# A change to a kernel

A Trainium2 kernel in raw Bass. Each change is traced through the code before it is run; then its result is given, and at the end why.

## The inputs

From the reference program:

~~~python
D_MODEL = 1024
BATCH = 1
SEQ = 256
DEPTH = 2
N_EVEN = (DEPTH + 1) // 2
N_ODD = DEPTH // 2
D_A = D_MODEL // 2
A_CONV = 3
D_B = D_MODEL // 2
POOL_WINDOWS = (2, 4, 8, 16)
POOL_GROUPS = len(POOL_WINDOWS)
POOL_GC = D_B // POOL_GROUPS
EV_IN = 3 * D_A + D_B
EV_MIX = D_A + D_B
D_C = D_MODEL // 2
HEAD_DIM = 64
H_C = D_C // HEAD_DIM
Q_BLOCK = 128
D_D = D_MODEL // 2
D_CONV = 31
OD_IN = 3 * D_C + H_C + 2 * D_D
OD_MIX = D_C + D_D
D_FF = int(math.ceil((8 * D_MODEL / 3) / 256) * 256)
ALPHA = (2.0 * DEPTH) ** 0.25
BETA = (8.0 * DEPTH) ** -0.25
LN_EPS = 1e-5
ATTN_HEADS = 8
ATTN_WIDTH = ATTN_HEADS * HEAD_DIM
GLA_HEADS = 4
GLA_DK = 64
GLA_DV = 128
GLA_K_WIDTH = GLA_HEADS * GLA_DK
GLA_V_WIDTH = GLA_HEADS * GLA_DV
GLA_GATE_RANK = 16
GLA_TAU = 16.0
GLA_CHUNK = 64
MIX_WIDTH = ATTN_WIDTH + GLA_V_WIDTH
IN_WIDTH = 3 * ATTN_WIDTH + 2 * GLA_K_WIDTH + 2 * GLA_V_WIDTH + GLA_GATE_RANK
D_FF_2 = -(-8 * D_MODEL // (3 * 256)) * 256
ROPE_THETA = 500000.0
def setup_inputs(seed=0):
    out = dict(first_inputs(seed))
    for name, value in second_inputs(seed + 1).items():
        if name != "x":
            out[name + "_2"] = value
    return out
def setup_inputs(seed=0):
    import zlib
    import numpy as np
    out = dict(_drawn_inputs(seed))
    spreads = {}
    factors = {'od_cn_b': 3.993}
    for name, (base, spread) in spreads.items():
        noise = np.random.default_rng([zlib.crc32(name.encode()), seed]).standard_normal(out[name].shape)
        drawn = base * np.exp(spread * noise) if base else spread * noise
        out[name] = __import__('jax').numpy.asarray(drawn.astype(out[name].dtype))
    for name, factor in factors.items():
        out[name] = (out[name] * factor).astype(out[name].dtype)
    return out
~~~

## The kernel

This version passes the check below. Parts that the changes do not touch are left out, as marked.

~~~python
from contextlib import ExitStack
import concourse.bass as bass
from concourse import mybir
ALU = mybir.AluOpType
ACT = mybir.ActivationFunctionType
AX_X = mybir.AxisListType.X
F32 = mybir.dt.float32
F32R = mybir.dt.float32r
I32 = mybir.dt.int32
P = 128
D = 1024
SEQ = 256
NT = SEQ // P
KD = D // P
CH = 512
D_FF = 2816
FC = 256
NC = D_FF // FC
KF = D_FF // P
HALF = D // 2
# ... lines 21 to 25 left out
HD = 64
# ... lines 27 to 41 left out
LAYERS = ("even", "odd", "hyb", "hyb")
# ... lines 43 to 45 left out
COLS = (EV_COLS, OD_COLS, HY_COLS, HY_COLS)
OD_F = 1536
# ... lines 48 to 53 stand in the diff
C_IDENT = 0
C_ONE = C_IDENT + P
# ... lines 56 to 60 left out
C_POOL = C_LEVEL + (len(LEVELS) - 1) * P
C_EYE = C_POOL + len(WINDOWS) * PAD
# ... lines 63 to 69 stand in the diff
LOOP = 3
MOVE_AFTER = {3: NC - 4, 7: NC - 3, 11: NC - 2, 13: NC - 1}
def shape_constants():
    import numpy as np
    c = np.zeros((P, N_CONST), np.float32)
# ... lines 75 to 90 left out
    for n, m in enumerate(LEVELS[1:]):
        blk = i // (2 * m)
        right = i // m % 2
# ... lines 94 to 97 left out
    c[:, C_EYE:C_EYE + 32] = np.tile(np.eye(32), (4, 1))
    return c
def tap_quads(taps):
    import numpy as np
    quads = np.zeros((4 * QUADS, HALF), np.float32)
# ... lines 103 to 108 stand in the diff
    def at(self, layer, i):
        return self.layers.index(layer) * self.per + i + 1
class Chain:
    def __init__(self, eng, sem):
        self.eng, self.sem, self.n = eng, sem, 0
# ... lines 114 to 119 left out
class Unit:
    def __init__(self, u, j=0):
        self.slot = u % N_W
        self.loads = u // N_W + j + 1
        self.n = u + N_W * j
        self.fresh = u < N_W
def blocks_kernel(nc, a, out):
    ctx = ExitStack()
    with ctx:
        top = [1280]
        def place(name, shape, dt, at=None):
            size = 4
            for n in shape[1:]:
                size *= n
            if at is None:
                at = top[0]
                top[0] += (size + 31) // 32 * 32
            return nc.alloc_sbuf_tensor_at(name, list(shape), dt, offset=at), at
        w_hi, _ = place("w_hi", [P, N_W, 2 * CH], F32R)
        w_lo, at_wl = place("w_lo", [P, N_W, 2 * CH], F32R)
        raw, _ = place("raw", [P, N_W, 2 * CH], F32, at_wl)
        x, _ = place("x", [P, NT, D], F32)
        a_hi, at_a = place("a_hi", [P, KD, SEQ], F32R)
        a_lo, _ = place("a_lo", [P, KD, SEQ], F32R)
        h_hi, at_h = place("h_hi", [P, KF, SEQ], F32R)
        h_lo, at_hl = place("h_lo", [P, KF, SEQ], F32R)
        rows, at_rows = place("rows", [P, 3, D], F32)
        nbuf, _ = place("nbuf", [P, D], F32)
        const, _ = place("const", [P, N_CONST], F32)
        pcol, _ = place("pcol", [P, 4, N_ROWS], F32)
        w_up, _ = place("w_up", [4 * RANK, 2, SEQ], F32)
        gate_w, _ = place("gate_w", [P, KD, 32 + GATES], F32R)
        low_w, _ = place("low_w", [P, KD, 2, 2, RANK], F32R)
        fbias, _ = place("fbias", [GATES, 1], F32)
        quads, _ = place("quads", [P, 2, QUADS, 4], F32)
        stat, _ = place("stat", [P, 160], F32)
        silu, at_s = place("silu", [P, 2, NT, FC], F32)
        glu, _ = place("glu", [P, 2, NT, FC], F32)
        turned, at_turned = place("turned", [P, LOOP, 4, 2, NT, 32], F32)
        moved, _ = place("moved", [P, LOOP, 4, 2 * NT, 32], F32)
        qk_moved, _ = place("qk_moved", [P, 4, 2, 4, NT, 32], F32)
# ... lines 161 to 167 stand in the diff
        def scratch(name, shape, slot):
            return place(name, shape, F32, int(at_m + 4096 * slot))[0]
        def late(name, shape, byte):
            return place(name, shape, F32, at_a + byte)[0]
        p_qk = scratch("p_qk", [P, NT, D], 0)
        qT, _ = place("qT", [P, 4, SEQ], F32, at_hl + Y_LO * SEQ * 4)
        kT, _ = place("kT", [P, 4, SEQ], F32, at_h)
        p_v = scratch("p_v", [P, NT, CH], 2)
        y_tok = scratch("y_tok", [P, NT, CH], 6)
        N_PROBS = 4
        probs = late("probs", [P, N_PROBS, 3 * P], 0)
        probsT = late("probsT", [P, 2, 3 * P], 6144)
        o_bias, _ = place("o_bias", [P, HEADS, 3 * P], F32, at_rows + 4 * D)
        cum_rows = nc.dram_tensor("cum_rows", (GATES, SEQ), F32, kind="Internal").ap()
        e_pc = scratch("e_pc", [P, NT, CH], 0)
        e_cT = scratch("e_cT", [P, 4, SEQ], 0)
        e_m = scratch("e_m", [P, 4, SEQ], 1)
        w_grp = scratch("w_grp", [P, 4, P], 4)
# ... lines 186 to 191 stand in the diff
        PADT = TAPS - 1
        o_d1 = scratch("o_d1", [P, NT, CH], 3)
        o_d2 = scratch("o_d2", [P, NT, CH], 4)
# ... lines 195 to 206 left out
        o_f, _ = place("o_f", [GATES, 4, SEQ], F32, at_s)
# ... lines 208 to 212 left out
        g_z, _ = place("g_z", [P, 2, SEQ], F32, at_s)
        g_e, _ = place("g_e", [P, 2, SEQ], F32, at_s + 2048)
        g_b, _ = place("g_b", [P, 2, SEQ], F32, at_s + 4096)
        g_lowT, _ = place("g_lowT", [4 * RANK, SEQ], F32, at_s + 6400)
        g_x = scratch("g_x", [P, 2, 2, SEQ], 6)
        g_att, _ = place("g_att", [P, 2 * GLA_H, P], F32, at_h + 4 * SEQ * 4)
        g_far, _ = place("g_far", [P, GLA_H, P], F32, at_hl + (Y_LO + 4) * SEQ * 4)
        ident = const[:, C_IDENT:C_IDENT + P]
# ... lines 221 to 238 left out
        ps = ctx.enter_context(nc.psum_tensor("ps", [P, 8, CH], F32))
        acc, tb = ps[:, 0:4, :], ps[:, 4:8, :]
        IN_BANK = ((0, 2), (1, 3))
# ... lines 242 to 270 left out
        def sem(name):
            return ctx.enter_context(nc.semaphore(name))
# ... lines 273 to 275 left out
        def stage(name, per, layers=None):
# ... lines 277 to 292 stand in the diff
            stage(n, NT, [k for k in bounds if not is_ln[k]]) for n in ("half_squared", "half_gained", "squared"))
        scaled = stage("scaled", NT, bounds)
        spread2 = stage("spread2", NT, [k for k in bounds if pre[k]])
        scaled2 = stage("scaled2", NT, [k for k in bounds if pre[k]])
# ... lines 297 to 303 stand in the diff
        o_gated, o_turned, o_padded = stage("o_gated", 3, [1]), stage("o_turned", 3, [1]), stage("o_padded", 1, [1])
        o_fsum, o_flow, o_fbiased, o_fcum = (stage(n, 1, [1]) for n in ("o_fsum", "o_flow", "o_fbiased", "o_fcum"))
        o_soft = stage("o_soft", 1, [1])
# ... lines 307 to 316 left out
        qk_squared, qk_in, q_joined = stage("qk_squared", 2, hyb), [sem(f"qk_in{s}") for s in range(2)], stage("q_joined", 1, hyb)
# ... lines 318 to 408 left out
        def right(ap, m):
# ... lines 410 to 412 left out
        def level_rows(h):
            return slice(GLA_DK * (h % 2), GLA_DK * (h % 2 + 1)), h // 2
        def kept_at(h, t):
# ... lines 416 to 434 stand in the diff
                for q in range(4):
                    k = slice(2 * q, 2 * q + 2)
                    load(Unit(unit0 + q, j), gate[:, k, c, :], up[:, k, c, :], True)
            def move(l, c):
                r = c % LOOP
                sp.wait_ge(h_turned.sem, h_turned.at(l, c))
                if c >= LOOP:
                    sp.wait_ge(h_low.sem, h_low.at(l, c - LOOP))
                elif l > 0:
                    sp.wait_ge(h_low.sem, h_low.at(l - 1, NC - 1))
# ... lines 445 to 448 left out
            def move_qk(l, part):
                sp.wait_ge(qk_squared.sem, qk_squared.at(l, part))
                for a in range(4):
                    for par in range(2):
                        sp.dma_start(qk_moved[64 * par:64 * (par + 1), a, part, :, :, :].rearrange("p b t j -> p (b t j)"),
                                     qk_square[32 * a:32 * (a + 1), par, :, part, :, :, :].rearrange("p u b t j -> p u (b t j)")
                                     ).then_inc(qk_in[part], 16)
# ... lines 456 to 474 stand in the diff
                    if LAYERS[l] == "hyb" and i in QK_MOVES:
# ... lines 476 to 485 left out
            for t in range(NT):
                for h in range(2):
                    half = slice(CH * h, CH * (h + 1))
                    sp.wait_ge(x_ready.sem, x_ready.at(NB - 1, 2 * t + h))
                    sp.dma_start(out[0, P * t:P * (t + 1), half], x[:, t, half]).then_inc(out_done, 16)
            sp.wait_ge(out_done, 16 * 2 * NT)
        @block.tensor
        def _(pe):
            def three_passes(bank, hi, lo, v, part, first, last):
                wh, wl = w_hi[:, v.slot, part], w_lo[:, v.slot, part]
                nc.tensor.matmul(ps[:, bank, :], hi, wh, start=first, stop=False)
                nc.tensor.matmul(ps[:, bank, :], hi, wl, start=False, stop=False)
                return nc.tensor.matmul(ps[:, bank, :], lo, wh, start=False, stop=last)
# ... lines 499 to 522 left out
            def channel_chunk(l, units, c, free_bank, hook):
                for half in range(2):
                    free_bank(c, half)
                for second in range(2):
                    for q, v in enumerate(units):
                        if not second:
                            pe.wait_ge(w_low, v.n + 1)
                        for half in range(2):
                            o = ps[:, in_bank(l, c)[half], SEQ * second:SEQ * (second + 1)]
                            b = 2 * half + second
                            for i in range(2):
                                k, part = 2 * q + i, slice(CH * i + P * b, CH * i + P * (b + 1))
                                wh, wl = w_hi[:, v.slot, part], w_lo[:, v.slot, part]
                                nc.tensor.matmul(o, wh, a_hi[:, k, :], start=(k == 0), stop=False)
                                nc.tensor.matmul(o, wl, a_hi[:, k, :], start=False, stop=False)
                                mm = nc.tensor.matmul(o, wh, a_lo[:, k, :], start=False, stop=(k == KD - 1))
                            if (second, q, half) == (1, 3, 0):
                                mm.then_inc(acc_done, 1)
                        if second:
                            mm.then_inc(w_used, 1)
                        if q % 2:
                            hook(c, 2 * second + q // 2)
            def spin(n):
# ... lines 546 to 590 stand in the diff
            def first_chunks(l, phase, u0, banks, free_bank, hook):
                kk = 2 * l + (phase == "C")
                for t in range(NT):
                    for c in range(2):
                        free_bank(c, t)
                        for q in range(4):
                            if c == 0 and q % 2 == 0:
                                pe.wait_ge(x_low.sem, x_low.at(kk, 2 * t + q // 2))
# ... lines 599 to 601 left out
                            pe.wait_ge(w_low, v.n + 1)
                            mm = in_unit(v, q, banks[c][t], t)
                            if t == 1:
                                mm.then_inc(w_used, 1)
                            elif q == 3:
                                mm.then_inc(acc_done, 1)
                            if t == 1:
                                hook(c, q)
            def out_units(l, units, t, halves=(0, 1)):
                for i in units:
# ... lines 612 to 614 left out
                    mm = rows_unit(Unit(U_B[l] + i), h_hi[:, k, :], h_lo[:, Y_LO + k, :], i == 0, i == KD - 1, (t,), halves)
# ... lines 616 to 619 left out
            def down(l):
# ... lines 621 to 627 left out
                for t in range(NT - final):
                    for k in range(joint, KF):
# ... lines 630 to 633 left out
                        mm = rows_unit(Unit(U_D[l] + k), h_hi[:, k, :], h_lo[:, k, :], False, k == KF - 1, (t,))
                        if t == 1:
                            mm.then_inc(w_used, 1)
                        elif k == KF - 1:
                            mm.then_inc(acc_done, 1)
                if final:
                    for h in range(2):
                        for k in range(joint, KF):
                            mm = rows_unit(Unit(U_D[l] + k), h_hi[:, k, :], h_lo[:, k, :], False, k == KF - 1, (1,), (h,))
                            if h:
# ... lines 644 to 655 stand in the diff
                    pe.wait_ge(x_ready.sem, x_ready.at(kk - 1, 2 * t + h))
                    for b in range(4):
                        for r in range(2):
                            group = slice(GROUP * r, GROUP * (r + 1))
                            tr = nc.tensor.transpose(tb[:, 2 * h + r, GROUP * b:GROUP * (b + 1)],
                                                     src[group, CH * h + P * b:CH * h + P * (b + 1)], ident[group, group])
                    tr.then_inc(x_turned.sem, 1)
            def turn_blocks(bank, src, col, st):
                for b in range(4):
                    for t in range(NT):
                        for r in range(2):
                            group, at = slice(GROUP * r, GROUP * (r + 1)), GROUP * (2 * b + t)
                            tr = nc.tensor.transpose(tb[:, bank + r, at:at + GROUP], src[group, t, col + P * b:col + P * (b + 1)],
                                                     ident[group, group])
                tr.then_inc(st.sem, 1)
            def turn_y_tile(t, src):
                for b in range(4):
                    for r in range(2):
                        group = slice(GROUP * r, GROUP * (r + 1))
                        tr = nc.tensor.transpose(tb[:, 2 * t + r, GROUP * b:GROUP * (b + 1)], src[group, P * b:P * (b + 1)],
                                                 ident[group, group])
                tr.then_inc(y_turned.sem, 1)
            def turn_tile(bank, src, st):
                for b in range(4):
                    tr = nc.tensor.transpose(ps[:, bank, P * b:P * (b + 1)], src[:, P * b:P * (b + 1)], ident)
                tr.then_inc(st.sem, 1)
            def forget_gates(bank, st):
                pe.wait_ge(tiny_done, 1)
                o = tb[0:32 + GATES, bank, 0:SEQ]
                for k in range(KD):
                    nc.tensor.matmul(o, gate_w[:, k, :], a_hi[:, k, :], start=(k == 0), stop=False)
                    mm = nc.tensor.matmul(o, gate_w[:, k, :], a_lo[:, k, :], start=False, stop=(k == KD - 1))
                mm.then_inc(st.sem, 1)
            def low_rank(l, bank, st):
                pe.wait_ge(tiny_done, 1)
                o = tb[0:2 * RANK, bank, 0:SEQ]
                for k in range(KD):
                    both = low_w[:, k, l - 2, :, :].rearrange("p s r -> p (s r)")
                    nc.tensor.matmul(o, both, a_hi[:, k, :], start=(k == 0), stop=False)
# ... lines 695 to 707 stand in the diff
                    pe.wait_ge(e_pooled.sem, e_pooled.at(0, 0))
                    pe.wait_ge(e_act.sem, e_act.at(0, 3))
                    pe.wait_ge(grp_in, 16)
                    for i in range(2):
                        for g in range(2 * i, 2 * i + 2):
                            mm = nc.tensor.matmul(tb[:, i, SEQ * (g % 2):SEQ * (g % 2 + 1)], w_grp[:, g, :], e_pool[:, g, :],
                                                  start=True, stop=True)
                        mm.then_inc(e_turned.sem, 1)
# ... lines 716 to 724 left out
            def odd_hook(c, q):
                if (c, q) == (0, 2):
                    forget_gates(2, o_fsum)
                if (c, q) == (2, 0):
                    pe.wait_ge(o_gated.sem, o_gated.at(1, 0))
                    for b in range(2):
                        for t in range(NT):
                            tr = nc.tensor.transpose(tb[:, 0, SEQ * b + P * t:SEQ * b + P * (t + 1)],
# ... lines 733 to 954 left out
            def turn_y(l, ready, first, tiles=range(NT)):
                src = g_o if ready is g_normed else o_tok if LAYERS[l] == "odd" else y_tok
                for t in tiles:
                    pe.wait_ge(ready.sem, ready.at(l, t))
                    if LAYERS[l] == "hyb":
                        turn_y_tile(t, src[:, t, :])
                    else:
                        turn_tile(4 + t, src[:, t, :], y_turned)
            for l in every:
# ... lines 964 to 971 stand in the diff
                if l == 0:
                    first_rows(hook)
                else:
                    first_chunks(l, "A", U_A[l], IN_BANK, free_in, hook)
# ... lines 976 to 999 left out
        def _(act):
            chain = Chain(act, act_step)
            fed = [0]
            def half_high(u, i):
# ... lines 1004 to 1013 stand in the diff
                    act.wait_ge(w_used, v.n - N_W + 1)
                nc.scalar.activation(w_hi[:, v.slot, :], raw[:, v.slot, :], ACT.Copy).then_inc(w_high, 1)
# ... lines 1016 to 1019 left out
            def x_split(kk, t):
                for h in range(2):
                    act.wait_ge(x_turned.sem, x_turned.at(kk, 2 * t + h))
                    nc.scalar.activation(as_groups(a_hi[:, 4 * h:4 * h + 4, P * t:P * (t + 1)]), by_group(2 * h),
                                         ACT.Copy).then_inc(x_high.sem, 1)
# ... lines 1025 to 1073 left out
            def chunk_out(l, c, t):
# ... lines 1075 to 1077 left out
                bank, f = acc[:, IN_BANK[c % 2][t], :], ACT.Copy
# ... lines 1079 to 1086 left out
                scale = -SCALE if (LAYERS[l], c) == ("hyb", 1) else 1.0
# ... lines 1088 to 1096 stand in the diff
                if c == 2:
                    for i in range(2):
# ... lines 1099 to 1104 stand in the diff
                                         scale=pcol[:, g, R_PSCALE:R_PSCALE + 1]).then_inc(e_high.sem, 1)
                for i in range(2):
                    act.wait_ge(e_dve.sem, e_dve.at(0, 2 + i))
                    nc.scalar.activation(h_hi[:, 2 * i:2 * i + 2, :], e_y[:, 2 * i:2 * i + 2, :], ACT.Copy).then_inc(e_high.sem, 1)
                feed(U_C[0])
                act.wait_ge(params_in, PARAMS)
                nc.scalar.activation(gate_w[:, :, 0:GATES], tiny_raw[:, :, 0:GATES], ACT.Copy)
                nc.scalar.activation(low_w[:, :, :, 0, :], tiny_raw[:, :, GATES:].rearrange("p k (l r) -> p k l r", l=2),
                                     ACT.Copy).then_inc(tiny_high, 1)
# ... lines 1114 to 1265 left out
            def split_y(l, which):
                for i in which:
                    b, t = y_part(l, i)
                    act.wait_ge(y_turned.sem, y_turned.at(l, i))
                    nc.scalar.activation(y_view(l, h_hi[:, b:b + 4, P * t:P * (t + 1)]), turned_y(l, t),
                                         ACT.Copy).then_inc(y_high.sem, 1)
            def silu_part(l, c, r, t):
# ... lines 1273 to 1275 left out
                nc.scalar.activation(silu[:, FFN_BUF[r], t, :], ps[:, ffn_bank(c, r, t), 0:FC], ACT.Silu).then_inc(silu_done, 1)
            def ffn_split(l, c, r, n):
                act.wait_ge(moved_in[r], n)
# ... lines 1279 to 1294 stand in the diff
                order = [(0, 0), (1, 0), (0, 1), (1, 1)] if l else [(0, 0), (0, 1), (1, 0), (1, 1)]
                order += [(c, t) for c in range(2, NA[l]) for t in range(NT)]
                for c, t in order:
# ... lines 1298 to 1303 left out
                    if l == 0 and (c, t) == (0, 1):
                        act.dma_start(const[:, C_POOL:N_CONST], a["shape_consts"][:, C_POOL:N_CONST]).then_inc(const_in, 16)
# ... lines 1306 to 1359 left out
        def _(dve):
# ... lines 1361 to 1363 left out
            def low(v):
                dve.wait_ge(w_high, v.n + 1)
                V.tensor_tensor(w_lo[:, v.slot, :], raw[:, v.slot, :], w_hi[:, v.slot, :].bitcast(F32), ALU.subtract).then_inc(w_low, 1)
# ... lines 1367 to 1370 left out
            def half_low(u, i):
                if i:
                    dve.wait_ge(w_high, u + 1)
                elif u:
                    dve.wait_ge(left_high, u)
                else:
                    dve.wait_ge(first_high, 1)
# ... lines 1378 to 1388 stand in the diff
                    part = slice(4 * h, 4 * h + 4), slice(P * t, P * (t + 1))
                    V.tensor_tensor(as_groups(a_lo[:, part[0], part[1]]), by_group(2 * h),
                                    as_groups(a_hi[:, part[0], part[1]].bitcast(F32)), ALU.subtract).then_inc(x_low.sem, 1)
            def boundary(k, t, first=0, second=0):
                l, ffn = divmod(k, 2)
                xt = x[:, t, :]
                dve.wait_ge(rows_in, rows_at(k))
                if (k, t) == (NB - 1, 1):
                    dve.wait_ge(half_squared.sem, half_squared.at(k, t))
                else:
# ... lines 1399 to 1404 stand in the diff
                            chain.step(ins)
# ... lines 1406 to 1421 left out
                    for h in range(2):
                        part = slice(CH * h, CH * (h + 1))
# ... lines 1424 to 1454 left out
                else:
# ... lines 1456 to 1465 left out
                    for h in range(2):
                        part = slice(CH * h, CH * (h + 1))
                        if t == 0:
                            V.tensor_scalar(nbuf[:, part], nbuf[:, part], rstd2[:, t:t + 1], None, ALU.mult).then_inc(x_ready.sem, 1)
# ... lines 1470 to 1481 left out
            def even_step(c):
                if c == 1:
                    for i in range(2):
                        dve.wait_ge(e_act.sem, e_act.at(0, i))
# ... lines 1486 to 1491 stand in the diff
                            w = pcol[:, b, R_EVCONV + 2 - tap:R_EVCONV + 3 - tap]
# ... lines 1493 to 1497 left out
                if c == 2:
# ... lines 1499 to 1507 left out
                    chain.step(V.tensor_tensor(e_sA[:, 2:4, 7:W], e_sB[:, 2:4, 7:W], e_sB[:, 2:4, 3:W - 4], ALU.add))
# ... lines 1509 to 1515 stand in the diff
                                                   const[:, C_POOL + PAD * g:C_POOL + PAD * (g + 1)], ALU.mult))
                        chain.step(V.scalar_tensor_tensor(e_pool[:, g, :], sums[g][:, g, PAD:], 1.0 / WINDOWS[g], e_u[:, g, PAD:],
                                                          ALU.mult, ALU.subtract))
                    chain.settle()
                    V.tensor_tensor(e_pool[:, :, 0:PAD], e_edge[:, :, :], e_u[:, :, PAD:2 * PAD], ALU.subtract).then_inc(e_pooled.sem, 1)
            def even_rest():
                for g in range(4):
                    dve.wait_ge(e_high.sem, e_high.at(0, 1 + 2 * (g // 2)))
                    V.scalar_tensor_tensor(h_lo[:, Y_LO + 4 + g, :], tb[:, g // 2, SEQ * (g % 2):SEQ * (g % 2 + 1)],
                                           pcol[:, g, R_PSCALE:R_PSCALE + 1], h_hi[:, 4 + g, :].bitcast(F32),
                                           ALU.mult, ALU.subtract).then_inc(e_low.sem, 1)
# ... lines 1527 to 1546 left out
            def convolve(n):
                for _ in range(min(n, len(taps))):
                    k, b = taps.pop(0)
                    w, src = pcol[:, b, R_DW + k:R_DW + k + 1], o_pad[:, b, k:k + SEQ]
# ... lines 1551 to 1559 left out
            def gate(t):
# ... lines 1561 to 1566 left out
                for i in range(2):
                    part = slice(P * (2 + i), P * (3 + i))
                    four = [u[:, t, part].rearrange("p (g c) -> p g c", g=4).unsqueeze(2).broadcast_to([P, 4, 4, 32])
                            for u in (o_d1, o_d2)]
                    done(V.tensor_tensor(o_rep[i][:, t, :, :, :], four[0], four[1], ALU.mult))
# ... lines 1572 to 1578 stand in the diff
                                        quads[:, i, :, :].rearrange("p q g -> p (q g)").unsqueeze(2).broadcast_to([P, 4 * QUADS, 32]),
                                        ALU.mult).then_inc(o_built.sem, 1)
                    for t in range(NT):
# ... lines 1582 to 1584 left out
                        if t == 0:
                            dve.wait_ge(o_flow.sem, o_flow.at(1, 0))
                            V.tensor_tensor(o_f[:, 0, :], tb[0:GATES, 2, 0:SEQ], o_f[:, 0, :], ALU.add).then_inc(o_fbiased.sem, 1)
# ... lines 1588 to 1594 stand in the diff
                    dve.wait_ge(o_gated.sem, o_gated.at(1, 2))
# ... lines 1596 to 1799 left out
            def split_y(l, which):
                for i in which:
                    b, t = y_part(l, i)
                    tok = slice(P * t, P * (t + 1))
# ... lines 1804 to 1817 left out
            def ffn_split(l, c, r):
                dve.wait_ge(h_high.sem, c + h_high.at(l, 0))
                hi, lo = (u[:, :, :].rearrange("p (c b) (t a j) -> p c (b t) a j", b=2, t=NT, a=4)[:, c, :, :, :]
                          for u in (h_hi, h_lo))
                src = moved[:, r, :, :, :].rearrange("p a f j -> p f a j")
                V.tensor_tensor(lo, src, hi.bitcast(F32), ALU.subtract).then_inc(h_low.sem, 1)
            V.memset(nbuf[:, 0:P + SEQ], 0.0).then_inc(blank_set, 1)
# ... lines 1825 to 1839 stand in the diff
                if l:
# ... lines 1841 to 1958 left out
def kernel(**inputs):
    import concourse.bacc as bacc
    import numpy as np
    from concourse.bass_utils import run_bass_kernel_spmd
    nc = bacc.Bacc("TRN2", target_bir_lowering=False, num_devices=1, dynamic_dma_scratch_size=1024)
# ... lines 1964 to 1969 stand in the diff
    result = run_bass_kernel_spmd(nc, [arrays], core_ids=[0])
    return result.results[0]["out"]
~~~

## The check

Each version is built for the chip and then run in the instruction-level simulator with its race detector on. The run must end, and the outputs must be finite and agree with the reference within bounds. A version can fail by a data race, a semaphore race, a deadlock, NaN or inf, wrong values, a read of memory that it has not written, or a refusal by the build. The simulator fills memory that was never written with NaN and refuses most reads of bytes that still belong to an earlier tile. The race detector takes semaphore waits and drains, with what follows from them, as order. Queue order serves between TensorE's matmuls and transposes, except in the row-tile case below; on another engine it does not order a compute instruction's write after an earlier compute instruction's read, whatever the distance. It also counts as data races, when nothing orders them, two engines on one PSUM bank and 32-partition quadrant, reads included; two matmuls from different row tiles of one tiling mode into one bank and quadrant; and two Pool instructions in which different Q7 cores both read or both write the same 16 partitions, the cores being counted from each operand's start partition. A wait on an engine's compute instruction covers its earlier compute instructions. Most reads of SBUF or PSUM bytes last written under another tensor's name are refused, padding included.

## Change 1, to the kernel above

~~~diff
--- before.py
+++ after.py
@@ -48,6 +48,7 @@
 HY_LOW = 3072
 GROUP = P // 2
 GATES = 8
+COLS_AT = (1, 2, 3, 3, 4, 4, 5, 5)
 TINY = {1: (0, GATES), 2: (GATES, RANK), 3: (GATES + RANK, RANK)}
 TINY_W = GATES + 2 * RANK
 LEVELS = (128, 64, 32, 16, 8, 4, 2, 1)
@@ -63,7 +64,6 @@
 N_CONST = C_EYE + 32
 R_EVCONV, R_PSCALE, R_DW, R_DWB, R_CNG, R_CNB, R_GLAB = 0, 3, 4, 35, 36, 37, 38
 N_ROWS = 39
-PROW = 16 * 7
 PARAMS = 16 * 11
 N_W = 12
 HALVED = 3
@@ -103,6 +103,14 @@
     quads[:TAPS] = taps
     quads = quads.reshape(QUADS, 4, 4, 4, 32).transpose(1, 4, 2, 0, 3)
     return np.ascontiguousarray(quads.reshape(P, 4, 4 * QUADS)[:, 2:].reshape(P, 2 * 4 * QUADS))
+def x_columns(x):
+    import numpy as np
+    return np.ascontiguousarray(x.T.reshape(KD, P, SEQ).transpose(1, 0, 2))
+def param_columns(arrays):
+    import numpy as np
+    rows = np.concatenate([arrays[n].reshape(-1, HALF) for n in (
+        "ev_conv_w", "ev_pool_scale", "od_dw_w", "od_dw_b", "od_cn_g", "od_cn_b", "gla_b_gate_2")])
+    return np.ascontiguousarray(rows.reshape(N_ROWS, 4, P).transpose(2, 1, 0))
 class Stage:
     def __init__(self, sem, per, layers):
         self.sem, self.per, self.layers = sem, per, layers
@@ -161,7 +169,6 @@
         qk_square, _ = place("qk_square", [P, 2, 2, 2, 4, NT, 32], F32, at_turned)
         assert top[0] <= nc.SBUF_PARTITION_SIZE_BYTES, top[0]
         tiny_raw, _ = place("tiny_raw", [P, KD, TINY_W], F32, at_s)
-        prow, _ = place("prow", [N_ROWS, HALF], F32, at_s + 4096)
         squares, _ = place("squares", [P, D], F32, at_s)
         Y_LO = KF - KD
         at_m = at_h + KD * SEQ * 4
@@ -186,6 +193,7 @@
         e_sB = scratch("e_sB", [P, 4, PAD + SEQ], 4.5)
         e_pool = scratch("e_pool", [P, 4, SEQ], 5.75)
         e_y = scratch("e_y", [P, 4, SEQ], 0)
+        x_cols = scratch("x_cols", [P, KD, SEQ], 2)
         e_u, _ = place("e_u", [P, 4, PAD + SEQ], F32, at_h)
         e_sA, _ = place("e_sA", [P, 4, PAD + SEQ], F32, at_hl + Y_LO * SEQ * 4)
         e_edge, _ = place("e_edge", [P, 4, PAD], F32, at_hl + (Y_LO + 5) * SEQ * 4)
@@ -277,16 +285,18 @@
             return Stage(sem(name), per, every if layers is None else layers)
         raw_in = [sem(f"raw_in{i}") for i in range(N_W)]
         x_in = [[sem(f"x_in{t}_{h}") for h in range(2)] for t in range(NT)]
-        const_in, prow_in, params_in, rows_in, out_done = sem("const_in"), sem("prow_in"), sem("params_in"), sem("rows_in"), sem("out_done")
+        ident_in, const_in, pcol_in, params_in, rows_in, out_done = sem("ident_in"), sem("const_in"), sem("pcol_in"), sem("params_in"), sem("rows_in"), sem("out_done")
         w_high, w_low, w_used = sem("w_high"), sem("w_low"), sem("w_used")
         left_in = [sem(f"left_in{u}") for u in range(HALVED)]
+        cols_in = [sem(f"cols_in{u}") for u in range(4)]
+        cols_high, cols_low = sem("cols_high"), sem("cols_low")
         first_high, left_high, left_low, grp_in, blank_set = sem("first_high"), sem("left_high"), sem("left_low"), sem("grp_in"), sem("blank_set")
         acc_done, last_half = sem("acc_done"), sem("last_half")
         a_out = sem("a_out")
         silu_done, glu_done = sem("silu_done"), sem("glu_done")
         h_turned, h_high, h_low = stage("h_turned", NC), stage("h_high", NC), stage("h_low", NC)
         bounds = list(range(NB))
-        x_turned, x_high, x_low = (stage(n, 4, bounds) for n in ("x_turned", "x_high", "x_low"))
+        x_turned, x_high, x_low = (stage(n, 4, bounds[1:]) for n in ("x_turned", "x_high", "x_low"))
         acc_read = stage("acc_read", NT, bounds)
         spread = stage("spread", NT, [k for k in bounds if is_ln[k]])
         half_squared, half_gained, squared = (
@@ -297,7 +307,7 @@
         x_sum = stage("x_sum", NT, [k for k in bounds if pre[k]])
         x_ready = stage("x_ready", 2 * NT, bounds)
         act_step, dve_step, pool_step = sem("act_step"), sem("dve_step"), sem("pool_step")
-        set_up, tiny_high, params_turned, params_out = sem("set_up"), sem("tiny_high"), sem("params_turned"), sem("params_out")
+        set_up, tiny_high = sem("set_up"), sem("tiny_high")
         tiny_done = sem("tiny_done")
         e_turned, e_act, e_dve = stage("e_turned", 3, [0]), stage("e_act", 4, [0]), stage("e_dve", 4, [0])
         e_pooled, e_high, e_low = stage("e_pooled", 1, [0]), stage("e_high", 6, [0]), stage("e_low", 6, [0])
@@ -416,19 +426,14 @@
             return 4 * (h % 2) + 2 * (h // 2) + t
         def far_at(h):
             return 2 * (h % 2) + h // 2
-        prow_rows = (
-            (R_EVCONV, a["ev_conv_w"][0]), (R_PSCALE, a["ev_pool_scale"]), (R_DW, a["od_dw_w"][0]), (R_DWB, a["od_dw_b"]),
-            (R_CNG, a["od_cn_g"]), (R_CNB, a["od_cn_b"]), (R_GLAB, a["gla_b_gate_2"].rearrange("(o l) n -> o (l n)", o=1)))
         block = ctx.enter_context(nc.Block())
         @block.sync
         def _(sp):
-            def load(v, left, right, split, whole=True, between=None):
+            def load(v, left, right, split, whole=True):
                 if not v.fresh:
                     sp.wait_ge(w_used, v.n - N_W + 1)
                 dst = raw[:, v.slot, :].rearrange("p (i h n) -> p i h n", i=2, h=2) if split else raw[:, v.slot, :]
                 sp.dma_start(dst[:, :, 0, :] if split else dst[:, 0:CH], left).then_inc(raw_in[v.slot] if whole else left_in[v.slot], 16)
-                if between:
-                    between()
                 sp.dma_start(dst[:, :, 1, :] if split else dst[:, CH:2 * CH], right).then_inc(raw_in[v.slot], 16)
             def ffn_chunk(l, c, j, unit0):
                 gate, up = w_ffn(l)
@@ -456,19 +461,23 @@
             def load_x(t, h):
                 half = slice(CH * h, CH * (h + 1))
                 sp.dma_start(x[:, t, half], a["x"][0, P * t:P * (t + 1), half]).then_inc(x_in[t][h], 16)
-            load_x(0, 0)
+            def load_cols(u):
+                k = slice(2 * u, 2 * u + 2)
+                sp.dma_start(x_cols[:, k, :], a["x_cols"][:, k, :]).then_inc(cols_in[u], 16)
             for l in every:
                 win = w_in(l).rearrange("(k p) n -> k p n", p=P)
                 for c, col in enumerate(COLS[l]):
                     for q in range(4):
                         load(Unit(U_A[l] + 4 * c + q), win[2 * q, :, col:col + CH], win[2 * q + 1, :, col:col + CH], False,
-                             l > 0 or c > 0 or q >= HALVED, (lambda: load_x(1, 0)) if (l, c, q) == (0, 0, 0) else None)
-                        if (l, c, q) == (0, 0, 1):
-                            load_x(0, 1)
-                            load_x(1, 1)
+                             l > 0 or c > 0 or q >= HALVED)
+                        if (l, c) == (0, 0) and q < HALVED:
+                            load_cols(q + 1)
                         if (l, c, q) == (0, 0, 3):
-                            for row, src in prow_rows:
-                                sp.dma_start(prow[row:row + src.shape[0], :], src).then_inc(prow_in, 16)
+                            sp.dma_start(pcol[:, :, :], a["param_cols"]).then_inc(pcol_in, 16)
+                        if (l, c, q) == (0, 2, 3):
+                            for t in range(NT):
+                                for h in range(2):
+                                    load_x(t, h)
                 wo = w_out(l).rearrange("(k p) n -> k p n", p=P)
                 for i, k in enumerate(out_order(l)):
                     load(Unit(U_B[l] + i), wo[k, :, 0:CH], wo[k, :, CH:D], False)
@@ -546,45 +555,35 @@
                 pe.wait_ge(blank_set, 1)
                 for _ in range(n):
                     nc.tensor.matmul(acc[:, 3, 0:SEQ], nbuf[:, 0:P], nbuf[:, P:P + SEQ], start=True, stop=True)
-            def half_unit(q, i, t):
-                pe.wait_ge(w_low if i else left_low, q + 1)
-                tok, k = slice(P * t, P * (t + 1)), 2 * q + i
-                return three_passes(IN_BANK[0][t], a_hi[:, k, tok], a_lo[:, k, tok], Unit(q), slice(CH * i, CH * (i + 1)),
-                                    k == 0, False)
-            def first_passes():
-                hi, lo, wh, wl = a_hi[:, 0, 0:P], a_lo[:, 0, 0:P], w_hi[:, 0, 0:CH], w_lo[:, 0, 0:CH]
-                bank = ps[:, IN_BANK[0][0], :]
-                pe.wait_ge(first_high, 1)
-                pe.wait_ge(x_high.sem, 1)
-                nc.tensor.matmul(bank, hi, wh, start=True, stop=False)
-                pe.wait_ge(left_low, 1)
-                nc.tensor.matmul(bank, hi, wl, start=False, stop=False)
-                pe.wait_ge(x_low.sem, 1)
-                nc.tensor.matmul(bank, lo, wh, start=False, stop=False)
+            def half_unit(u, i):
+                k, part = 2 * u + i, slice(CH * i, CH * (i + 1))
+                hi, lo = ([s[:, k, P * t:P * (t + 1)] for t in range(NT)] for s in (a_hi, a_lo))
+                wh, wl = w_hi[:, u, part], w_lo[:, u, part]
+                bank = [ps[:, IN_BANK[0][t], :] for t in range(NT)]
+                if i:
+                    pe.wait_ge(w_high, u + 1)
+                elif u:
+                    pe.wait_ge(left_high, u)
+                else:
+                    pe.wait_ge(first_high, 1)
+                pe.wait_ge(cols_high, COLS_AT[k])
+                for t in range(NT):
+                    nc.tensor.matmul(bank[t], hi[t], wh, start=(k == 0), stop=False)
+                pe.wait_ge(w_low if i else left_low, u + 1)
+                for t in range(NT):
+                    nc.tensor.matmul(bank[t], hi[t], wl, start=False, stop=False)
+                pe.wait_ge(cols_low, COLS_AT[k])
+                for t in range(NT):
+                    mm = nc.tensor.matmul(bank[t], lo[t], wh, start=False, stop=False)
+                return mm
             def first_rows(hook):
-                spin(3)
-                turn_half(0, 0)
-                spin(2)
-                turn_half(1, 0)
-                first_passes()
-                pe.wait_ge(x_low.sem, 2)
-                half_unit(0, 0, 1)
-                half_unit(0, 1, 0)
-                half_unit(0, 1, 1).then_inc(w_used, 1)
-                half_unit(1, 0, 0)
-                half_unit(1, 0, 1)
-                turn_half(0, 1)
-                half_unit(1, 1, 0)
-                turn_half(1, 1)
-                half_unit(1, 1, 1).then_inc(w_used, 1)
-                pe.wait_ge(x_low.sem, 3)
-                half_unit(2, 0, 0)
-                pe.wait_ge(x_low.sem, 4)
-                half_unit(2, 0, 1)
-                half_unit(2, 1, 0)
-                half_unit(2, 1, 1).then_inc(w_used, 1)
+                spin(7)
+                for u in range(HALVED):
+                    half_unit(u, 0)
+                    half_unit(u, 1).then_inc(w_used, 1)
                 v = Unit(3)
                 pe.wait_ge(w_low, v.n + 1)
+                pe.wait_ge(cols_low, COLS_AT[KD - 1])
                 in_unit(v, 3, IN_BANK[0][0], 0).then_inc(acc_done, 1)
                 in_unit(v, 3, IN_BANK[0][1], 1).then_inc(w_used, 1)
                 hook(0, 3)
@@ -644,12 +643,6 @@
                                 mm.then_inc(w_used, 1)
                         if h == 0:
                             mm.then_inc(last_half, 1)
-            def turn_half(t, h):
-                pe.wait_ge(const_in, 16)
-                pe.wait_ge(x_in[t][h], 16)
-                for b in range(4):
-                    tr = nc.tensor.transpose(tb[:, 2 * h + t, P * b:P * (b + 1)], x[:, t, CH * h + P * b:CH * h + P * (b + 1)], ident)
-                tr.then_inc(x_turned.sem, 1)
             def turn_x(kk, t):
                 src = nbuf[:, :] if pre[kk - 1] else x[:, t, :]
                 for h in range(2):
@@ -695,13 +688,8 @@
                     mm = nc.tensor.matmul(o, both, a_lo[:, k, :], start=False, stop=(k == KD - 1))
                 mm.then_inc(st.sem, 1)
             def even_hook(c, q):
-                if (c, q) == (1, 3):
-                    pe.wait_ge(prow_in, PROW)
-                    for b in range(4):
-                        tr = nc.tensor.transpose(tb[:, 3, N_ROWS * b:N_ROWS * (b + 1)], prow[:, P * b:P * (b + 1)],
-                                                 ident[0:N_ROWS, 0:N_ROWS])
-                    tr.then_inc(params_turned, 1)
                 if (c, q) == (2, 0):
+                    pe.wait_ge(ident_in, 16)
                     pe.wait_ge(a_out, out_at(0, 0, 1))
                     turn_blocks(0, e_pc, 0, e_turned)
                 if (c, q) == (3, 2):
@@ -964,8 +952,8 @@
                 hook = {"even": even_hook, "odd": odd_hook, "hyb": hyb_hook(l)}[LAYERS[l]]
                 def free_in(c, t):
                     if (l, c) == (0, 3):
-                        pe.wait_ge(params_out, 1)
-                    elif c >= 2:
+                        return
+                    if c >= 2:
                         pe.wait_ge(a_out, out_at(l, c - 2, t))
                     elif l > 0:
                         pe.wait_ge(acc_read.sem, acc_read.at(2 * l - 1, t))
@@ -1004,10 +992,9 @@
                 act.wait_ge(raw_in[u] if i else left_in[u], 16)
                 cols = slice(CH * i, CH * (i + 1))
                 nc.scalar.activation(w_hi[:, u, cols], raw[:, u, cols], ACT.Copy).then_inc(w_high if i else left_high, 1)
-            def first_split(t, h):
-                act.wait_ge(x_turned.sem, 2 * h + t + 1)
-                nc.scalar.activation(a_hi[:, 4 * h:4 * h + 4, P * t:P * (t + 1)],
-                                     tb[:, 2 * h + t, :].rearrange("p (b n) -> p b n", b=4), ACT.Copy).then_inc(x_high.sem, 1)
+            def cols_split(first, last):
+                act.wait_ge(cols_in[first // 2], 16)
+                nc.scalar.activation(a_hi[:, first:last, :], x_cols[:, first:last, :], ACT.Copy).then_inc(cols_high, 1)
             def high(v):
                 act.wait_ge(raw_in[v.slot], v.loads * 32 - (16 if v.slot < HALVED else 0))
                 if not v.fresh:
@@ -1088,9 +1075,6 @@
                 nc.scalar.activation(dst, bank, f, scale=scale).then_inc(a_out, 1)
             def even_step(c):
                 if c == 1:
-                    act.wait_ge(params_turned, 1)
-                    nc.scalar.activation(pcol[:, :, :], tb[:, 3, 0:4 * N_ROWS].rearrange("p (b r) -> p b r", b=4),
-                                         ACT.Copy).then_inc(params_out, 1)
                     act.wait_ge(e_turned.sem, e_turned.at(0, 0))
                     for i in range(2):
                         nc.scalar.activation(in_blocks(e_cT[:, 2 * i:2 * i + 2, :]), blocks(0, i), ACT.Copy).then_inc(e_act.sem, 1)
@@ -1099,6 +1083,7 @@
                         tile_done(act, i, 0, "A", 2)
                         nc.scalar.activation(e_u[:, 2 * i:2 * i + 2, PAD:], by_block(in_bank(0, 2)[i]), ACT.Copy).then_inc(e_act.sem, 1)
             def even_rest():
+                act.wait_ge(pcol_in, 16)
                 for g in range(4):
                     act.wait_ge(e_turned.sem, e_turned.at(0, 1 + g // 2))
                     nc.scalar.activation(h_hi[:, 4 + g, :], tb[:, g // 2, SEQ * (g % 2):SEQ * (g % 2 + 1)], ACT.Copy,
@@ -1279,16 +1264,18 @@
                 dst = h_hi[:, :, :].rearrange("p (c b) (t a j) -> p c (b t) a j", b=2, t=NT, a=4)[:, c, :, :, :]
                 src = moved[:, r, :, :, :].rearrange("p a f j -> p f a j")
                 nc.scalar.activation(dst, src, ACT.Copy).then_inc(h_high.sem, 1)
-            act.dma_start(ident, a["shape_consts"][:, C_IDENT:C_IDENT + P]).then_inc(const_in, 16)
-            first_split(0, 0)
-            first_split(1, 0)
+            act.dma_start(x_cols[:, 0:2, :], a["x_cols"][:, 0:2, :]).then_inc(cols_in[0], 16)
+            act.dma_start(ident, a["shape_consts"][:, C_IDENT:C_IDENT + P]).then_inc(ident_in, 16)
+            cols_split(0, 1)
+            cols_split(1, 2)
             half_high(0, 1)
             half_high(1, 0)
+            cols_split(2, 4)
             half_high(1, 1)
-            first_split(0, 1)
             half_high(2, 0)
-            first_split(1, 1)
+            cols_split(4, 6)
             half_high(2, 1)
+            cols_split(6, 8)
             fed[0] = HALVED
             feed(8)
             for l in every:
@@ -1378,11 +1365,10 @@
                 cols = slice(CH * i, CH * (i + 1))
                 V.tensor_tensor(w_lo[:, u, cols], raw[:, u, cols], w_hi[:, u, cols].bitcast(F32),
                                 ALU.subtract).then_inc(w_low if i else left_low, 1)
-            def first_split(t, h):
-                dve.wait_ge(x_high.sem, 2 * h + t + 1)
-                part = slice(4 * h, 4 * h + 4), slice(P * t, P * (t + 1))
-                V.tensor_tensor(a_lo[:, part[0], part[1]], tb[:, 2 * h + t, :].rearrange("p (b n) -> p b n", b=4),
-                                a_hi[:, part[0], part[1]].bitcast(F32), ALU.subtract).then_inc(x_low.sem, 1)
+            def cols_split(first, last):
+                dve.wait_ge(cols_high, COLS_AT[first])
+                V.tensor_tensor(a_lo[:, first:last, :], x_cols[:, first:last, :], a_hi[:, first:last, :].bitcast(F32),
+                                ALU.subtract).then_inc(cols_low, 1)
             def x_split(kk, t):
                 for h in range(2):
                     dve.wait_ge(x_high.sem, x_high.at(kk, 2 * t + h))
@@ -1399,6 +1385,8 @@
                     tile_done(dve, t, l, "D" if ffn else "B")
                 if is_ln[k]:
                     for h in range(2):
+                        if k == 0:
+                            dve.wait_ge(x_in[t][h], 16)
                         xh = x[:, t, CH * h:CH * (h + 1)]
                         ins = V.scalar_tensor_tensor(xh, xh, ALPHA, acc[:, 2 * t + h, :], ALU.mult, ALU.add)
                         if h == 0:
@@ -1486,6 +1474,7 @@
                         tile_done(dve, i, 0, "A", 1)
                         V.tensor_tensor(e_m[:, 2 * i:2 * i + 2, :], by_block(in_bank(0, 1)[i]), e_cT[:, 2 * i:2 * i + 2, :], ALU.mult).then_inc(e_dve.sem, 1)
                     dve.wait_ge(e_dve.sem, e_dve.at(0, 1))
+                    dve.wait_ge(pcol_in, 16)
                     for tap in range(3):
                         chain.settle()
                         for b in range(4):
@@ -1509,7 +1498,7 @@
                     chain.settle()
                     chain.step(V.tensor_tensor(e_sB[:, 3, 15:W], e_sA[:, 3, 15:W], e_sA[:, 3, 7:W - 8], ALU.add))
                     chain.settle()
-                    dve.wait_ge(const_in, 16 * 2)
+                    dve.wait_ge(const_in, 16)
                     sums = (e_sA, e_sB, e_sA, e_sB)
                     for g in range(4):
                         chain.step(V.tensor_tensor(e_edge[:, g, :], sums[g][:, g, PAD:2 * PAD],
@@ -1572,7 +1561,7 @@
             def odd_step(c, end):
                 if c == 1:
                     dve.wait_ge(quads_in, 16)
-                    dve.wait_ge(const_in, 16 * 2)
+                    dve.wait_ge(const_in, 16)
                     eye = const[:, C_EYE:C_EYE + 32].unsqueeze(1).broadcast_to([P, 4 * QUADS, 32])
                     for i in range(2):
                         V.tensor_tensor(o_w[i][:, :, :, :].rearrange("p q g c -> p (q g) c"), eye,
@@ -1588,7 +1577,7 @@
                     dve.wait_ge(o_soft.sem, o_soft.at(1, 0))
                     chain.step(V.scalar_tensor_tensor(o_f[:, 0, :], o_f[:, 0, :], 0.0, o_f[:, 3, :], ALU.min, ALU.subtract))
                     chain.settle()
-                    dve.wait_ge(const_in, 16 * 3)
+                    dve.wait_ge(const_in, 16 * 2)
                     ones = const[0:GATES, C_ONE:C_ONE + 1].broadcast_to([GATES, SEQ])
                     V.tensor_tensor_scan(o_f[:, 1, :], ones, o_f[:, 0, :], 0.0, ALU.mult, ALU.add).then_inc(o_fcum.sem, 1)
                     dve.wait_ge(o_turned.sem, o_turned.at(1, 0))
@@ -1825,15 +1814,16 @@
             dve.wait_ge(left_in[0], 16)
             V.tensor_copy(w_hi[:, 0, 0:CH], raw[:, 0, 0:CH]).then_inc(first_high, 1)
             half_low(0, 0)
-            first_split(0, 0)
-            first_split(1, 0)
+            cols_split(0, 1)
             half_low(0, 1)
+            cols_split(1, 2)
             half_low(1, 0)
+            cols_split(2, 4)
             half_low(1, 1)
-            first_split(0, 1)
             half_low(2, 0)
-            first_split(1, 1)
+            cols_split(4, 6)
             half_low(2, 1)
+            cols_split(6, 8)
             fed[0] = HALVED
             feed(8)
             for l in every:
@@ -1964,6 +1954,8 @@
     arrays = {name: np.ascontiguousarray(inputs[name]) for name in INPUTS}
     arrays["shape_consts"] = shape_constants()
     arrays["dw_quads"] = tap_quads(arrays["od_dw_w"][0])
+    arrays["x_cols"] = x_columns(arrays["x"][0])
+    arrays["param_cols"] = param_columns(arrays)
     aps = {name: nc.dram_tensor(name, v.shape, mybir.dt.from_np(v.dtype), kind="ExternalInput").ap() for name, v in arrays.items()}
     out = nc.dram_tensor("out", (1, SEQ, D), F32, kind="ExternalOutput").ap()
     blocks_kernel(nc, aps, out)
~~~

### Trace

**Step 1: the hunks in order.**
- `COLS_AT` is added and `PROW` removed. `x_columns` and `param_columns` are new host arrays.
- Tensor `prow` goes. `x_cols` [P, 8, 256] arrives at scratch slot 2.
- Semaphores `ident_in`, `pcol_in`, `cols_in` ×4, `cols_high` and `cols_low` arrive. `prow_in`, `params_turned` and `params_out` go. `x_turned/x_high/x_low` now cover `bounds[1:]`.
- SP: `between` goes, `load_cols(1..3)` follow units 0 to 2, one `pcol` DMA follows unit 3, and `load_x` moves after chunk 2.
- PE: `half_unit` and `first_rows` are rewritten, `turn_half` goes, the parameter transpose goes, `ident_in` is waited at (2,0), and `free_in(0,3)` returns without a wait.
- ACT and DVE: `cols_split` replaces `first_split`, and there are new waits on `pcol_in` and `x_in`. The `const_in` thresholds fall by 16.
- Host: two more input arrays.

**Step 2: host layouts.** `x.T.reshape(8,128,256).transpose(1,0,2)` gives [p,k,s] = x[s, 128k+p]. The removed transposes put x[128t+n, 512h+128b+p] at `a_hi[p, 4h+b, 128t+n]`, which is the same element. `param_columns` gives [p,b,r] = rows[r, 128b+p], as the old transpose did. The rows count 3 + 1 + 31 + 1 + 1 + 1 + 1 = 39, the last being two 256-wide gate biases flattened. The starts 0, 3, 4, 35, 36, 37, 38 match the `R_` constants.

**Step 3: does `x_cols` overlap something live?** `at_m` is `at_h` + 8192, so slot 2 starts at `at_h` + 16384 and the tensor ends at `at_h` + 24576. `h_hi` is 22528 bytes, so `x_cols` covers `h_hi` blocks 16 to 21 and `h_lo` blocks 0 and 1. Even-layer scratch: `e_pc`, `e_cT` and `e_y` take slot 0 and `e_m` slot 1, ending at `at_m` + 8192. `w_grp` starts at slot 4, `at_m` + 16384. `e_u` takes 4352 bytes at `at_h`; `e_sA` starts at `h_lo` block 14. None touches slots 2 and 3.

Later writers include the layer-0 FFN split, `o_d1` and `p_v`. They follow results of the PE, which has waited `cols_low` ≥ 5. DVE counts 5 only after reading, and only after `cols_high` 5 from ACT. So both engines' reads precede overwriting, and that order comes from semaphores, including DVE's own reads before its `h_lo` writes.

**Step 4: counts of `cols_high` and `cols_low`.** ACT calls (0,1), (1,2), (2,4), (4,6), (6,8), making 1 to 5. DVE calls the same five in the same order. `COLS_AT` = (1,2,3,3,4,4,5,5) names the call that covers each k. ACT waits `cols_in[first // 2]`: indices 0, 0, 1, 2, 3. Index 0 comes from ACT's own DMA of columns 0:2; 1 to 3 come from `load_cols(q + 1)` with q = 0, 1, 2. Each has one DMA of 16, so no two transfers share a count. DVE reads `x_cols` behind `cols_high`, hence behind the DMA.

**Step 5: can the start-up order lock?** ACT after (0,1) and (1,2): `half_high(0,1)`, `(1,0)`, columns 2:4, `(1,1)`, `(2,0)`, 4:6, `(2,1)`, 6:8. All of these wait on DMAs alone. DVE makes `first_high`, then `half_low(0,0)`, columns 0:1, `half_low(0,1)` on `w_high` 1, columns 1:2, `half_low(1,0)` on `left_high` 1, and so on. `first_high` waits on a DMA and `half_low(0,0)` on `first_high`; each of the others follows an ACT call that needs nothing from DVE. The first 12 weight units are fresh, so SP reaches every `load_cols`. No cycle is present.

**Step 6: `half_unit` operands and order.** For u=0, i=0: `first_high` 1 and `cols_high` 1, then both tokens with `start` true into banks 0 and 2; then `left_low` 1; then `cols_low` 1. For u=1, i=1: k = 3, `w_high` ≥ 2, `cols_high` 3, `w_low` ≥ 2, `cols_low` 3. For u=2, i=1: k = 5, `w_high` 3, count 4. `in_unit(v, 3, ...)` waits `w_low` ≥ 4 and `cols_low` 5, which covers k = 6 and 7. The two open groups sit in different banks, so neither start flag clears the other, as the Trainium skill's PSUM page has it. `w_used` gains 3 and then 1, one per unit, as before. `spin(7)` writes bank 3, reading `nbuf` behind `blank_set`; chunk 1's later start there is a PE write too.

**Step 7: is `free_in(0,3)` safe without a wait?** `in_bank` is left out. The old wait, `params_out`, followed only ACT's read of tb bank 3, which is bank 7. Chunk 1 is read by DVE in `e_m`, and `params_out` did not cover that read; the tb 0 and 1 copies come after it on ACT. So the old wait could guard neither banks 1 and 3 nor 4 and 5, and the old version passed. That leaves banks 6 and 7. Their earlier users were `turn_half(t, 1)` and the parameter transpose, both removed. The Trainium skill's PSUM page makes two engines on one bank and quadrant a collision, but no engine now touches banks 6 and 7 before chunk 3 in the printed layer-0 lines. The suspicion closes.

**Step 8: `pcol`.** The DMA fills all of [P,4,39] and raises `pcol_in` by 16. DVE waits for it before the tap loop in `even_step(1)`, ahead of its pooled-scale use in `even_rest`. ACT waits before its scale operand. Later layers on these engines are behind those waits. Pool's code is left out, so any read there is not judged.

**Step 9: `ident` and `const_in`.** PE waits `ident_in` at (2,0) before its first use of `ident` in `turn_blocks`. With that transfer off `const_in`, `C_POOL` is the first 16. The waits drop from 32 to 16 and from 48 to 32, consistently. The issue line of the remaining constant load is left out, but its place relative to the DVE wait is not changed. Any other `const_in` wait is unseen.

**Step 10: `x` and its stages.** `load_x` fills four halves, each with its own semaphore. The first printed reader is `boundary(0, t)`, which has `dve.wait_ge(x_in[t][h], 16)` for k == 0 inside `is_ln[k]`; layer 0 uses the `ALPHA` form, so that branch is the one taken. `turn_x` uses kk − 1, after `x_ready`. Stage calls on `x_low` shown use kk = 2l with l ≥ 1; without bound 0 both increments and targets shift by 4 together. No kk = 0 call remains in print.

**Step 11: semaphores.** Eight arrive and three go, a net of five. The full total cannot be formed from the printed lines, and the growth is small.

**Step 12: forecast.** No printed line leaves a fault. The riskiest new access is chunk 3's unguarded PSUM write, closed by the removal of both earlier users of banks 6 and 7. Next is `x_cols` over `h_hi/h_lo`, closed by `pe.wait_ge(cols_low, COLS_AT[KD - 1])`. The version is expected to pass; the remaining risk is in unseen readers of `pcol` or `const_in`.

Verdict before the run: it passes the check (chance of passing: 86 in 100).

### Result

The version passed the check. It also gave the right result on a Trainium2 chip.

## Why change 1 passed

A near version failed with a semaphore race:

~~~text
SemaphoreRace: PE (I-1781) waits for semaphore $116 const_in >= 16, which can be met by Activation (I-7555) (incremented it to 16) and also by Activation (I-7590) (incremented it to 32): on hardware the wait may pass after either.
~~~

From that version to this one:

~~~diff
--- before.py
+++ after.py
@@ -286,5 +286,5 @@
         raw_in = [sem(f"raw_in{i}") for i in range(N_W)]
         x_in = [[sem(f"x_in{t}_{h}") for h in range(2)] for t in range(NT)]
-        const_in, pcol_in, params_in, rows_in, out_done = sem("const_in"), sem("pcol_in"), sem("params_in"), sem("rows_in"), sem("out_done")
+        ident_in, const_in, pcol_in, params_in, rows_in, out_done = sem("ident_in"), sem("const_in"), sem("pcol_in"), sem("params_in"), sem("rows_in"), sem("out_done")
         w_high, w_low, w_used = sem("w_high"), sem("w_low"), sem("w_used")
         left_in = [sem(f"left_in{u}") for u in range(HALVED)]
@@ -690,5 +690,5 @@
             def even_hook(c, q):
                 if (c, q) == (2, 0):
-                    pe.wait_ge(const_in, 16)
+                    pe.wait_ge(ident_in, 16)
                     pe.wait_ge(a_out, out_at(0, 0, 1))
                     turn_blocks(0, e_pc, 0, e_turned)
@@ -1266,5 +1266,5 @@
                 nc.scalar.activation(dst, src, ACT.Copy).then_inc(h_high.sem, 1)
             act.dma_start(x_cols[:, 0:2, :], a["x_cols"][:, 0:2, :]).then_inc(cols_in[0], 16)
-            act.dma_start(ident, a["shape_consts"][:, C_IDENT:C_IDENT + P]).then_inc(const_in, 16)
+            act.dma_start(ident, a["shape_consts"][:, C_IDENT:C_IDENT + P]).then_inc(ident_in, 16)
             cols_split(0, 1)
             cols_split(1, 2)
@@ -1499,5 +1499,5 @@
                     chain.step(V.tensor_tensor(e_sB[:, 3, 15:W], e_sA[:, 3, 15:W], e_sA[:, 3, 7:W - 8], ALU.add))
                     chain.settle()
-                    dve.wait_ge(const_in, 16 * 2)
+                    dve.wait_ge(const_in, 16)
                     sums = (e_sA, e_sB, e_sA, e_sB)
                     for g in range(4):
@@ -1562,5 +1562,5 @@
                 if c == 1:
                     dve.wait_ge(quads_in, 16)
-                    dve.wait_ge(const_in, 16 * 2)
+                    dve.wait_ge(const_in, 16)
                     eye = const[:, C_EYE:C_EYE + 32].unsqueeze(1).broadcast_to([P, 4 * QUADS, 32])
                     for i in range(2):
@@ -1578,5 +1578,5 @@
                     chain.step(V.scalar_tensor_tensor(o_f[:, 0, :], o_f[:, 0, :], 0.0, o_f[:, 3, :], ALU.min, ALU.subtract))
                     chain.settle()
-                    dve.wait_ge(const_in, 16 * 3)
+                    dve.wait_ge(const_in, 16 * 2)
                     ones = const[0:GATES, C_ONE:C_ONE + 1].broadcast_to([GATES, SEQ])
                     V.tensor_tensor_scan(o_f[:, 1, :], ones, o_f[:, 0, :], 0.0, ALU.mult, ALU.add).then_inc(o_fcum.sem, 1)
~~~

The easiest place to break was the identity load's count. Before the change, `turn_half` had PE wait `const_in` at 16 before `x_turned`, and ACT's `first_split` waited for `x_turned`. ACT therefore issued its `C_POOL` load, also counted on `const_in`, only after PE's wait had passed.

The change removes `turn_half` and the parameter transpose, so PE first needs `ident` at `(c, q) == (2, 0)`. By then ACT may already have issued the `C_POOL` load at `(c, t) == (0, 1)`, and no printed wait makes ACT hold it for PE or for the identity load's own increment.

The near version kept both loads on `const_in`. Its message says PE's wait for 16 can be met by ACT's I-7555 or I-7590; these are likely the identity load and the `C_POOL` load. That either increment may satisfy the wait is the message's rule. The Trainium skill's DMA page gives the chip-side reason: when two transfers in flight share a semaphore, early completions of the later one can fill the count before the earlier one has landed.

This version gives the identity load `ident_in`, which PE alone is seen to wait on, and lowers the three DVE `const_in` targets by 16 to match. The version passed and was right on the chip; the near version on a chip is not run.

The trace in hindsight. The forecast was right. Step 9 decided it by matching `ident_in` and the lowered counts, but it did not ask which increments could meet one wait, the near version's actual fault.

Step 7 is false in "followed only ACT's read of tb bank 3": by the check's rule, `params_out` also covered ACT's earlier reads, `first_split` and the chunk 0 copies from banks 0 and 2. Its elimination of banks was thus incomplete.

Step 10 is false in "use kk = 2l with l ≥ 1": the printed line is `kk = 2 * l + (phase == "C")`, so odd values occur too.

Step 10's branch choice, step 7's `in_bank` and step 9's remaining constant load rest on left-out lines. The passing run settles those doubts for the check.

To carry over. When a change moves a semaphore wait later, check whether another DMA counted on the same semaphore can now be issued before that wait passes without being ordered after the increments that the wait counts; the removed waits may have been what held it back.
